# A change to a kernel

A Trainium2 kernel in raw Bass. Each change is traced through the code before it is run; then its result is given, and at the end why.

## The inputs

From the reference program:

~~~python
D_MODEL = 1024
BATCH = 1
SEQ = 1024
DEPTH = 1
PLE_DIM = 256
EPS = 1e-6
GLA_HEADS = 4
GLA_DK = 64
GLA_DV = 128
GLA_RANK = 16
GLA_TAU = 16.0
GLA_CHUNK = 64
GLA_WIDTH = GLA_HEADS * GLA_DV
NSA_HEADS = 8
NSA_KV_HEADS = 2
NSA_GROUP = NSA_HEADS // NSA_KV_HEADS
NSA_DH = 64
NSA_WIDTH = NSA_HEADS * NSA_DH
NSA_KVW = NSA_KV_HEADS * NSA_DH
CMP_LEN = 32
CMP_STRIDE = 16
CMP_HIDDEN = 2 * NSA_DH
SLC_BLOCK = 64
SLC_TOPN = 16
WINDOW = 512
Q_BLOCK = 128
N_BRANCH = 3
ROPE_THETA = 500000.0
ROPE_DIM = NSA_DH // 4
MIX_WIDTH = GLA_WIDTH + NSA_WIDTH
SPLIT_SIZES = [
    GLA_HEADS * GLA_DK,
    GLA_HEADS * GLA_DK,
    GLA_WIDTH,
    GLA_RANK,
    GLA_WIDTH,
    NSA_WIDTH,
    NSA_KVW, NSA_KVW,
    NSA_KVW, NSA_KVW,
    NSA_KVW, NSA_KVW,
    NSA_HEADS * N_BRANCH,
    NSA_WIDTH,
]
IN_WIDTH = int(sum(SPLIT_SIZES))
SPLIT_POINTS = [int(v) for v in np.cumsum(SPLIT_SIZES)[:-1]]
kernel_name = "hymba_gla_nsa_sandwich_ple"
_drawn_inputs = setup_inputs
def setup_inputs(seed: int = 0) -> dict:
    key = jax.random.key(seed)
    ks = jax.random.split(key, 24)
    f32 = jnp.float32
    def nrm(k, shape, scale):
        return jax.random.normal(k, shape, f32) * scale
    def gain(k, shape):
        return 1.0 + 0.01 * jax.random.normal(k, shape, f32)
    L = DEPTH
    return {
        "x": nrm(ks[0], (BATCH, SEQ, D_MODEL), 1.0),
        "p": nrm(ks[1], (DEPTH, BATCH, SEQ, PLE_DIM), 1.0),
        "pre_norm": gain(ks[2], (L, D_MODEL)),
        "w_in": nrm(ks[3], (L, D_MODEL, IN_WIDTH), D_MODEL ** -0.5),
        "gla_a_up": nrm(ks[4], (L, GLA_RANK, GLA_HEADS * GLA_DK), GLA_RANK ** -0.5),
        "gla_a_bias": nrm(ks[5], (L, GLA_HEADS * GLA_DK), 0.1),
        "gla_out_norm": gain(ks[6], (L, GLA_DV)),
        "cmp_pos_k": nrm(ks[7], (L, CMP_LEN, NSA_DH), 0.02),
        "cmp_w1_k": nrm(ks[8], (L, CMP_LEN * NSA_DH, CMP_HIDDEN), (CMP_LEN * NSA_DH) ** -0.5),
        "cmp_w2_k": nrm(ks[9], (L, CMP_HIDDEN, NSA_DH), CMP_HIDDEN ** -0.5),
        "cmp_pos_v": nrm(ks[10], (L, CMP_LEN, NSA_DH), 0.02),
        "cmp_w1_v": nrm(ks[11], (L, CMP_LEN * NSA_DH, CMP_HIDDEN), (CMP_LEN * NSA_DH) ** -0.5),
        "cmp_w2_v": nrm(ks[12], (L, CMP_HIDDEN, NSA_DH), CMP_HIDDEN ** -0.5),
        "w_out": nrm(ks[13], (L, MIX_WIDTH, D_MODEL), MIX_WIDTH ** -0.5),
        "post_norm": gain(ks[14], (L, D_MODEL)),
        "ple_proj": nrm(ks[15], (L, PLE_DIM, D_MODEL), PLE_DIM ** -0.5),
        "ple_gate": nrm(ks[16], (L, D_MODEL, D_MODEL), D_MODEL ** -0.5),
        "ple_norm": gain(ks[17], (L, D_MODEL)),
    }
def setup_inputs(seed=0):
    import zlib
    import numpy as np
    out = dict(_drawn_inputs(seed))
    spreads = {}
    factors = {'pre_norm': 4.432,
     'gla_out_norm': 46.924,
     'cmp_pos_k': 90.107,
     'cmp_pos_v': 157.159,
     'post_norm': 124.55,
     'ple_norm': 200.0,
     'gla_a_bias': 2.776}
    for name, (base, spread) in spreads.items():
        noise = np.random.default_rng([zlib.crc32(name.encode()), seed]).standard_normal(out[name].shape)
        drawn = base * np.exp(spread * noise) if base else spread * noise
        out[name] = __import__('jax').numpy.asarray(drawn.astype(out[name].dtype))
    for name, factor in factors.items():
        out[name] = (out[name] * factor).astype(out[name].dtype)
    return out
~~~

## The kernel

This version passes the check below. Parts that the changes do not touch are left out, as marked.

~~~python
from contextlib import ExitStack
import numpy as np
import concourse.bass as bass
from concourse import mybir
F32 = mybir.dt.float32
F32R = mybir.dt.float32r
BF16 = mybir.dt.bfloat16
U16 = mybir.dt.uint16
U32 = mybir.dt.uint32
ALU = mybir.AluOpType
ACT = mybir.ActivationFunctionType
P = 128
SEQ, DM = 1024, 1024
NT = SEQ // P
KD = DM // P
EPS = 1e-6
GH, GDK, GDV, RANK = 4, 64, 128, 16
NH, NKV, DH = 8, 2, 64
GRP = NH // NKV
CLEN, CSTR = 32, 16
NCMP = (SEQ - CLEN) // CSTR + 1
CROWS = SEQ // CSTR + NCMP
WINDOW = 512
WT = WINDOW // P + 1
ROT = DH // 4 // 2
THETA = 500000.0
PLE = 256
GQ, GK, GV_, GA, GZ_ = 0, 256, 512, 1024, 1040
NQ_, NKC, NKS, NG_, NZ_ = 1552, 2064, 2320, 2832, 2856
LEVELS = (2, 4, 8, 16, 32, 64, 128)
C_ID, C_COS, C_SIN, C_CCOS, C_CSIN, C_V31, C_HALF = 0, 128, 192, 256, 264, 272, 273
C_END = 274
M_SLC, M_WIN, M_CMP = 0, SEQ, SEQ + WT * P
M_END = M_CMP + NCMP + 7 * 8 + 1
def shape_constants():
# ... lines 36 to 49 left out
    k = np.arange(P)[None, :]
    low = 0xF14A
    m = np.zeros((P, M_END), np.uint16)
    m[:, SEQ - P:SEQ] = np.where(k <= q, 0, low)
    m[:, M_WIN:M_WIN + P] = np.where(k > q, 0, low)
    m[:, M_WIN + (WT - 1) * P:M_WIN + WT * P] = np.where(k <= q, 0, low)
    i = np.arange(M_END - M_CMP)[None, :] - 7 * 8
    m[:, M_CMP:] = np.where(i * CSTR + CLEN - 1 <= q, 0, low)
    j, t = np.arange(P)[:, None], np.arange(P)[None, :]
    g = np.zeros((P, len(LEVELS) + 1, P), np.float32)
    g[:, 0] = j == t
    for n, z in enumerate(LEVELS):
        g[:, n + 1] = (j // z == t // z) & (j % z < z // 2) & (t % z >= z // 2)
    return c, m, g.reshape(P, -1)
def chunk_plan():
    return [("gqk", True, KD, 8, 512), ("gv", False, KD, 8, 512), ("kv3", False, KD, 8, 512),
            ("nq", False, KD, 8, 512), ("ag", True, KD, 6, 304), ("gz", False, KD, 8, 512),
            ("nz", True, KD, 8, 512),
            ("wo0", False, KD, 8, 512), ("wo1", False, KD, 8, 512),
            ("pg0", False, KD, 8, 512), ("pg1", False, KD, 8, 512),
            ("pp0", False, PLE // P, 8, 512), ("pp1", False, PLE // P, 8, 512)]
def build_program(nc, a):
# ... lines 72 to 75 left out
    RAW, SPLIT = 3, 3
# ... lines 77 to 79 left out
    def region(kb):
        at = used[0]
        used[0] += int(kb * 1024)
        return at
    def sb(name, shape, dt, at):
        return nc.alloc_sbuf_tensor_at(name, shape, dt, offset=at)
    R1 = region(64)
    R2 = region(18)
    R3 = region(32)
    R4 = region(22)
# ... lines 90 to 98 left out
    GQK = sb("gla_qkT", [P, 4, SEQ], F32, R3)
    GV = sb("gla_v", [P, NT, 512], F32, R3 + 16384)
    KSW = sb("rot_keys", [P, NT, 4, DH], F32, R4)
    AG = sb("gate_rank_T", [P, SEQ], F32, R4 + 8192)
    SG = sb("sigmoid_tmp", [P, 2, 512], F32, R4 + 12288)
    RT = sb("rot_tmp", [P, 3, 512], F32, R4 + 16384)
    VS = sb("v_hi_lo", [P, NT, 2, NKV, P], F32R, R5)
    XN = sb("x_tok", [P, NT, DM], F32, R6)
    NQ = sb("nsa_q", [P, NT, NH, DH], F32, R6)
    DC = sb("cmp_in", [P, 2, NKV, SEQ], F32, R6 + 16384)
    NZ = sb("nsa_zT", [P, 4, SEQ], F32, R6 + 16384)
    W1 = sb("cmp_w1", [P, 2, 16, P], F32, R7)
    GZ = sb("gla_z", [P, NT, 512], F32, R7)
    small = [R8]
    def sm(name, shape, dt=F32, size=4):
        n = size
        for s in shape[1:]:
            n *= s
        at = small[0]
        small[0] += (n + 31) // 32 * 32
        assert small[0] <= R8 + int(7.8 * 1024)
        return sb(name, shape, dt, at)
    CT = sm("consts", [P, C_END])
    gpre = sm("pre_gain", [P, KD])
    st = sm("stats", [P, 3, 8])
    GT = sm("gates", [P, NT, NH, 3])
    VC = sm("vc_hi_lo", [P, NKV, P], F32R)
    KCN = sm("kc_tok", [P, NKV, DH])
    NM = sm("neg_max", [P, 4 * 48])
    SU = sm("exp_sum", [P, 4 * 48])
    RG = sm("gate_over_sum", [P, 4 * 48])
    ident = CT[:, C_ID:C_ID + P]
    W2 = sm("cmp_w2", [P, 2, DH])
    PB = sm("cmp_pos", [P, 2, 16])
    HC = sb("cmp_h", [P, 2, P], F32, R6 + 16384)
    HCT = sb("cmp_hT", [P, 2, 128], F32, R6 + 17408)
    SC = sb("cmp_sig", [P, 2, P], F32, R6 + 18432 + 0)
    GAU = sb("gla_a_up", [P, 256], F32, R4 + 20480)
    GGN = sb("gla_gain", [P, GDV], F32, R4 + 21504)
    GBI = sb("gla_bias", [P, 2], F32, R4 + 22016)
    XB = sb("gla_x", [P, 2, 2, SEQ], F32, R1)
    GB = sb("gla_b", [P, 2, SEQ], F32, R1 + 16384)
    QTI = sb("gla_q_dec", [P, 2, SEQ], F32, R1 + 24576)
    KTI = sb("gla_k_dec", [P, 2, SEQ], F32, R1 + 32768)
    KTN = sb("gla_k_dec_tok", [P, NT, 256], F32, R1 + 40960)
    ATT = sb("gla_att", [P, NT, GH, P], F32, R1 + 49152)
    OG = sb("gla_o", [P, NT, 512], F32, R1)
    GM = sb("gla_masks", [P, 8, P], F32, R2)
    ONE = sb("gla_ones", [P, P], F32, R2 + 4096)
    GS = sb("gla_state", [P, 2, 2, P], F32, R2 + 4608)
    GBL = sb("gla_decay_last", [P, 2, NT], F32, R2 + 6656)
    GSS = sb("gla_ss", [P, 3, NT * GH], F32, R2 + 6784)
    GSQ = sb("gla_sq", [P, GH, P], F32, R2 + 8192)
    QS = sb("qT_hi_lo", [P, NH, SEQ], F32R, R1)
    K1 = sb("kT_hi_hi", [P, 4, SEQ], F32R, R1 + 32768)
    K2 = sb("kT_lo_lo", [P, 4, SEQ], F32R, R1 + 49152)
    PSL = sb("p_slc", [P, 2, GRP, SEQ], F32, R3)
    PWN = sb("p_win", [P, 2, GRP, WT * P], F32, R4)
    PCM = sb("p_cmp", [P, 2, GRP, 64], F32, R4 + 20480)
    PTh = sb("pT_hi", [P, 4, 512], F32R, R2)
    PTl = sb("pT_lo", [P, 4, 512], F32R, R2 + 8192)
    KC1 = sb("kcT_hi_hi", [P, NKV, 64], F32R, R2 + 16384)
    KC2 = sb("kcT_lo_lo", [P, NKV, 64], F32R, R2 + 16896)
    MK = sb("masks", [P, M_END], U16, R6)
    OB = sb("o_low_half", [64, 512], F32, R6 + 4096)
    OT = sb("o_sum", [P, 2, P], F32, R6 + 6144)
# ... lines 165 to 168 left out
    H = sb("h_tok", [P, NT, DM], F32, R1 + 32768)
    MIX = sb("mixed", [P, NT, DM], F32, R3)
    GPO = sb("post_gain", [P, DM], F32, R4)
    GPL = sb("ple_gain", [P, DM], F32, R4 + 4096)
    TMP = sb("out_tmp", [P, 2, DM], F32, R4 + 8192)
    HTh = sb("hT_hi", [P, KD, SEQ], F32R, R1)
    HTl = sb("hT_lo", [P, KD, SEQ], F32R, R6)
    GATE = sb("ple_gate_e", [P, NT, DM], F32, R3)
    PR = sb("p_tok", [P, NT, PLE], F32, R5)
    pTh = sb("pT_ple_hi", [P, 2, SEQ], F32R, R7)
    pTl = sb("pT_ple_lo", [P, 2, SEQ], F32R, R7 + 8192)
    PSUM = ctx.enter_context(nc.psum_tensor("psum", [P, 8, 512], F32))
    def bank(i):
        return PSUM[:, i, :]
    def sem(name):
        return ctx.enter_context(nc.semaphore(name))
# ... lines 185 to 191 left out
    s_bank = sem("bank_done")
    s_eva, s_evd = sem("bank_read_act"), sem("bank_read_dve")
    s_sig, s_vhi, s_gain = sem("sigmoid_made"), sem("v_hi_made"), sem("gla_z_gained")
    s_d, s_p, s_a = sem("dve_chain"), sem("pool_chain"), sem("act_chain")
    s_cmp, s_csig, s_ch, s_cht, s_chc, s_cout, s_cvh, s_cend = (
        sem("cmp_hidden"), sem("cmp_sigmoid"), sem("cmp_silu"), sem("cmp_turned"),
        sem("cmp_hT"), sem("cmp_out"), sem("cmp_v_hi"), sem("cmp_end"))
    s_pow = sem("pool_mean")
    s_gm, s_mk, s_h, s_pin, s_gn = sem("gla_masks_in"), sem("masks_in"), sem("x_again_in"), sem("p_in"), sem("gains_in")
    s_la, s_z, s_sp, s_b = sem("gla_rank_up"), sem("gla_z_made"), sem("gla_softplus"), sem("gla_b_made")
    s_dec_d, s_dec_e, s_dec_x = sem("decay_diff"), sem("decay_exp"), sem("decay_mul")
    s_lv, s_cp = sem("level_scores"), sem("level_taken")
    s_kt, s_ktn, s_ds, s_st, s_o, s_og = (
        sem("k_turned"), sem("k_tok"), sem("state_add"), sem("state_new"), sem("gla_out"), sem("gla_out_read"))
    s_oss, s_orms, s_gend = sem("gla_sumsq"), sem("gla_rms"), sem("gla_end")
    s_qtr, s_qhi, s_qlo = sem("qk_turned"), sem("qk_hi"), sem("qk_lo")
    s_qk, s_ttr, s_exp, s_rg, s_norm = (
        sem("scores"), sem("scores_masked"), sem("probs"), sem("gate_over_sum"), sem("probs_scaled"))
    s_normd, s_norma = sem("probs_scaled_dve"), sem("probs_scaled_act")
    s_pt, s_phi, s_plo, s_pv = sem("probs_turned"), sem("pT_hi_made"), sem("pT_lo_made"), sem("pv_done")
    s_ob, s_oev, s_nend = sem("o_half_copied"), sem("o_read"), sem("nsa_tile_end")
# ... lines 213 to 219 left out
    def reader(c, b):
        name = chunks[c][0]
        if name in plain:
            return "A" if b % 2 == 0 else "D"
        if name == "ag":
            return "A" if b in (0, 1, 2, 4) else "D"
        return "A" if name in ("pg0", "pg1") else "D"
# ... lines 227 to 229 left out
    for c, b in order:
        e = reader(c, b)
        n_read[e] += 1
        read_count[c, b] = n_read[e]
    def wait_read(eng, c, b):
        eng.wait_ge(s_eva if reader(c, b) == "A" else s_evd, read_count[c, b])
    def wait_chunk_read(eng, c, upto=None):
        last = {reader(c, b): b for b in range(chunks[c][3])}
        for b in last.values():
            wait_read(eng, c, b)
    piece = [(c, k) for c in range(len(chunks)) for k in range(chunks[c][2])]
    used_count = []
    for c, k in piece:
        used_count.append((used_count[-1] if used_count else 0) + (k < chunks[c][2] - 1))
    def wait_used(eng, i):
        c, k = piece[i]
        if k < chunks[c][2] - 1:
            eng.wait_ge(s_wused, used_count[i])
        else:
            eng.wait_ge(s_bank, bank0[c + 1])
    def raw_count(i):
        return sum(16 * (3 if chunks[piece[j][0]][0] == "ag" else 1) for j in range(i % RAW, i + 1, RAW))
    def halves(ap, z, first):
        v = ap.rearrange("p c (n z) -> p (c n) z", z=z)
        return v[:, :, 0:z // 2] if first else v[:, :, z // 2:z]
    qorder = [t for i in range(NT // 2) for t in (i, NT - 1 - i)]
    FP = 1000
    TRING, ORING = 2, 2
    steps = [(kv, qt, br) for kv in range(NKV) for qt in qorder for br in range(3)]
    def span(qt, br):
        if br == 0:
            return 0, NCMP
        n = qt + 1 if br == 1 else min(qt + 1, WT)
        return (qt + 1 - n) * P, n * P
    units = []
# ... lines 265 to 270 left out
    def whole(u):
        return u % FP == FP - 1
    def lows(u):
        return sum(not whole(v) for v in range(u + 1))
    def attention_timeline():
        ops, after = {}, {}
# ... lines 277 to 334 left out
    def probs(s):
        kv, qt, br = steps[s]
        return (PCM, PSL, PWN)[br][:, (s // 3) % 2]
    def spread(copy, b):
        n, half = divmod(b - 2, 2)
        ps, t0 = bank(b), half * 512
        for kv in range(NKV):
            src = ps[64 * kv:64 * kv + 64]
            copy(DC[0:64, n, kv, t0:t0 + 512], src)
            ins = copy(DC[64:128, n, kv, t0:t0 + 511], src[:, 1:512]) if t0 == 0 else \
                copy(DC[64:128, n, kv, t0 - 1:t0 + 511], src)
        return ins
    block = ctx.enter_context(nc.Block())
    @block.sync
    def _(sp):
        sp.dma_start(CT[:], a["consts"]).then_inc(s_const, 16)
        sp.dma_start(gpre[:], a["pre_norm"][0].rearrange("(k p) -> p k", p=P),
                     allow_slow_non_contiguous=True).then_inc(s_const, 16)
        for t in range(NT):
            sp.dma_start(XN[:, t], a["x"][0, t * P:(t + 1) * P, :]).then_inc(s_x[t], 16)
        def load_piece(i):
            c, k = piece[i]
            name = chunks[c][0]
            if i >= RAW:
                sp.wait_ge(s_wlo, i - RAW + 1)
            dst, s_in = raw[:, i % RAW], s_raw[i % RAW]
            rows = slice(k * P, (k + 1) * P)
            w = a["w_in"][0]
            if name == "ag":
                sp.dma_start(dst[:, 0:24], w[rows, NG_:NG_ + 24]).then_inc(s_in, 16)
                sp.dma_start(dst[:, 32:48], w[rows, GA:GA + RANK]).then_inc(s_in, 16)
                sp.dma_start(dst[:, 48:304], w[rows, NKC:NKC + 256]).then_inc(s_in, 16)
                return
            if name[:2] in ("wo", "pg", "pp"):
                w = {"wo": a["w_out"], "pg": a["ple_gate"], "pp": a["ple_proj"]}[name[:2]][0]
                col = 512 * int(name[2])
            else:
                col = {"gqk": GQ, "gv": GV_, "kv3": NKS, "nq": NQ_, "gz": GZ_, "nz": NZ_}[name]
            sp.dma_start(dst, w[rows, col:col + 512]).then_inc(s_in, 16)
        for i in range(piece0[1]):
            load_piece(i)
        for n, (w1, w2, pe) in enumerate((("cmp_w1_k", "cmp_w2_k", "cmp_pos_k"),
                                          ("cmp_w1_v", "cmp_w2_v", "cmp_pos_v"))):
            for l in range(16):
                sp.dma_start(W1[:, n, l], a[w1][0, l * P:(l + 1) * P, :]).then_inc(s_small, 16)
            sp.dma_start(W2[:, n], a[w2][0]).then_inc(s_small, 16)
            sp.dma_start(PB[:, n], a[pe][0].rearrange("(l a) d -> (a d) l", a=2),
                         allow_slow_non_contiguous=True).then_inc(s_small, 16)
        sp.dma_start(GAU[32:32 + RANK, :], a["gla_a_up"][0]).then_inc(s_small, 16)
        sp.dma_start(GBI[:], a["gla_a_bias"][0].rearrange("(c p) -> p c", p=P),
                     allow_slow_non_contiguous=True).then_inc(s_small, 16)
        sp.dma_start(GGN[:], a["gla_out_norm"][0].partition_broadcast(P)).then_inc(s_small, 16)
        for i in range(piece0[1], piece0[cidx["wo0"]]):
            load_piece(i)
        wait_used(sp, piece0[cidx["wo0"]] - 1)
        sp.dma_start(GM[:], a["gla_masks"].rearrange("p (l j) -> p l j", l=8)).then_inc(s_gm, 16)
        sp.wait_ge(s_qtr, 8)
        sp.dma_start(MK[:], a["masks"]).then_inc(s_mk, 16)
        sp.wait_ge(s_pv, len(units))
        for i in range(piece0[cidx["wo0"]], piece0[cidx["wo0"]] + RAW):
            load_piece(i)
        for t in range(NT):
            sp.dma_start(H[:, t], a["x"][0, t * P:(t + 1) * P, :]).then_inc(s_h, 16)
        sp.dma_start(GPO[:], a["post_norm"][0].partition_broadcast(P)).then_inc(s_gn, 16)
        sp.dma_start(GPL[:], a["ple_norm"][0].partition_broadcast(P)).then_inc(s_gn, 16)
        sp.dma_start(PR[:], a["p"][0, 0].rearrange("(t p) d -> p t d", p=P)).then_inc(s_pin, 16)
        for i in range(piece0[cidx["wo0"]] + RAW, len(piece)):
            load_piece(i)
        for t in range(NT):
            sp.wait_ge(s_eo, t + 1)
            sp.dma_start(a["out"][0, t * P:(t + 1) * P, :], H[:, t]).then_inc(s_out, 16)
        sp.wait_ge(s_out, 16 * NT)
    @block.tensor
    def _(pe):
# ... lines 409 to 451 left out
        def xt(k):
            return XTh[:, k], XTl[:, k]
# ... lines 454 to 481 left out
        pe.wait_ge(s_cend, 1)
        project("gz", xt)
        project("nz", xt)
        wait_chunk_read(pe, cidx["nz"])
        for ct in range(2):
            for half in range(2):
                pe.matmul(bank(ct * 2 + half), GAU[32:32 + RANK, ct * P:(ct + 1) * P],
                          AG[32:32 + RANK, half * 512:half * 512 + 512],
                          start=True, stop=True).then_inc(s_la, 1)
        for lev in range(8):
            for t in range(NT):
                u = lev * NT + t
                if u == 0:
                    pe.wait_ge(s_z, 4)
                if u >= 4:
                    pe.wait_ge(s_cp, u - 3)
                if t == 0 and lev >= 1:
                    pe.wait_ge(s_dec_x, 2 * lev)
                for h in range(GH):
                    r = slice(64 * (h % 2), 64 * (h % 2) + 64)
                    ct, ts = h // 2, slice(t * P, (t + 1) * P)
                    if lev == 0:
                        lhs, rhs = GQK[r, 2 + ct, ts], GQK[r, ct, ts]
                    else:
                        z = LEVELS[lev - 1]
                        lhs = XB[r, (lev - 1) % 2, ct, ts]
                        rhs = lhs.rearrange("p (n z) -> p n z", z=z)[:, :, z // 2:z]
                    w = P // 2 if lev else P
                    mm = pe.matmul(bank(u % 4 * 2 + h % 2)[:, ct * w:(ct + 1) * w], lhs, rhs,
                                   start=True, stop=True)
                mm.then_inc(s_lv, 1)
        pe.wait_ge(s_cp, 64)
        pe.wait_ge(s_p, 2)
        for w in range(4):
            for i in range(4):
                t, ct = 2 * w + i // 2, i % 2
                mm = pe.transpose(bank(w)[:, i * P:(i + 1) * P], KTI[:, ct, t * P:(t + 1) * P], ident)
            mm.then_inc(s_kt, 1)
        pe.wait_ge(s_ktn, 4)
        for t in range(NT):
            if t < NT - 1:
# ... lines 523 to 527 left out
                mm.then_inc(s_ds, 1)
            if t >= 2:
                pe.wait_ge(s_og, t - 1)
            if t >= 1:
                pe.wait_ge(s_st, t)
            for h in range(GH):
                ct, par = h // 2, h % 2
                r = slice(64 * par, 64 * par + 64)
                out = bank(4 + 2 * (t % 2) + par)[:, ct * P:(ct + 1) * P]
                mm = pe.matmul(out, ATT[:, t, par * 2 + ct], GV[:, t, h * P:(h + 1) * P],
                               start=True, stop=(t == 0))
                if t:
                    mm = pe.matmul(out, QTI[r, ct, t * P:(t + 1) * P], GS[r, t % 2, ct],
                                   start=False, stop=True)
            mm.then_inc(s_o, 1)
        pe.wait_ge(s_og, NT)
        pe.wait_ge(s_gend, NT)
        for u in range(13):
            if u >= 8:
# ... lines 547 to 579 left out
        def tile_made(u):
            if whole(u):
                pe.wait_ge(s_phi, u + 1)
            else:
                pe.wait_ge(s_plo, lows(u))
# ... lines 585 to 597 left out
        def values(u):
# ... lines 599 to 608 left out
            if whole(u):
                pe.matmul(bank(6 + j % ORING), v.bitcast(F32), PTh[0:n, u % 4].bitcast(F32),
                          start=first, stop=last).then_inc(s_pv, 1)
                return
            pe.matmul(bank(6 + j % ORING), v, PTh[0:n, u % 4], start=first, stop=False)
            pe.matmul(bank(6 + j % ORING), v, PTl[0:n, u % 4], start=False, stop=last).then_inc(s_pv, 1)
        for kind, n in timeline:
            if kind == "score":
# ... lines 617 to 629 left out
        def mixed(k):
            return (MGh[:, k], MGl[:, k]) if k < 4 else (MNh[:, k - 4], MNl[:, k - 4])
# ... lines 632 to 656 left out
    def _(act):
        chain = [0]
        def link(ins):
            chain[0] += 1
            ins.then_inc(s_a, 1)
            act.wait_ge(s_a, chain[0])
# ... lines 663 to 666 left out
        def split_hi(i):
            c, k = piece[i]
            w = chunks[c][4]
            act.wait_ge(s_raw[i % RAW], raw_count(i))
            if i >= SPLIT:
                wait_used(act, i - SPLIT)
            act.activation(Wh[:, i % SPLIT, 0:w], raw[:, i % RAW, 0:w], ACT.Copy).then_inc(s_whi, 1)
# ... lines 674 to 725 left out
        def chunk_work(c, start):
            for k in range(start, chunks[c][2]):
                split_hi(piece0[c] + k)
                if k == 1 and c > 0 and chunks[c - 1][0] not in ("ag", "nz"):
                    read_out(c - 1)
# ... lines 731 to 741 left out
        read_out(cidx["nz"])
        act.wait_ge(s_z, 4)
        link(act.activation(XB[:, 0], GB[:], ACT.Abs))
        link(act.activation(XB[:, 0], XB[:, 0], ACT.Exp, scale=-1.0))
        act.activation(XB[:, 0], XB[:, 0], ACT.Ln, bias=1.0).then_inc(s_sp, 1)
        act.wait_ge(s_b, 1)
        act.activation(QTI[:], GB[:], ACT.Exp, scale=1.0 / 16).then_inc(s_dec_e, 1)
        act.activation(GBL[:], GB[:].rearrange("p c (t j) -> p c t j", j=P)[:, :, :, P - 1], ACT.Exp,
                       scale=1.0 / 16)
        act.wait_ge(s_dec_d, 1)
        act.activation(KTI[:], KTI[:], ACT.Exp, scale=1.0 / 16).then_inc(s_dec_e, 1)
        for lev, z in enumerate(LEVELS):
            x = XB[:, lev % 2]
            act.wait_ge(s_dec_d, lev + 2)
            act.activation(halves(x, z, True), halves(x, z, True), ACT.Exp, scale=-1.0 / 16)
            act.activation(halves(x, z, False), halves(x, z, False), ACT.Exp, scale=1.0 / 16).then_inc(s_dec_e, 1)
        for w in range(4):
            act.wait_ge(s_kt, w + 1)
            act.activation(KTN[:, 2 * w:2 * w + 2].rearrange("p t c -> p (t c)"), bank(w),
                           ACT.Copy).then_inc(s_ktn, 1)
        for t in range(NT):
            act.wait_ge(s_o, t + 1)
            b = 4 + 2 * (t % 2)
            link(act.activation(OG[:, t].rearrange("p (c r d) -> p r c d", c=2, r=2),
                                PSUM[:, b:b + 2, 0:256].rearrange("p r (c d) -> p r c d", c=2), ACT.Copy))
            for h in range(GH):
                ins = act.activation(GSQ[:, h], OG[:, t, h * P:(h + 1) * P], ACT.Square,
                                     accum_out=GSS[:, 0, t * GH + h:t * GH + h + 1])
            ins.then_inc(s_og, 1)
        for u in range(13):
            act.wait_ge(s_qtr, u + 1)
            cols = slice(u % 2 * 512, u % 2 * 512 + 512)
            for par in range(2):
                ps = bank(u % 8)[64 * par:64 * par + 64]
                if u < 8:
                    ins = act.activation(QS[0:64, u // 2 * 2 + par, cols], ps, ACT.Copy)
# ... lines 778 to 784 left out
        def exponent(n):
            s, g = divmod(n, GRP)
            kv, qt, br = steps[s]
            nk = span(qt, br)[1]
            act.wait_ge(s_ttr, n + 1)
            act.activation(probs(s)[:, g, 0:nk], probs(s)[:, g, 0:nk], ACT.Exp, bias=NM[:, n:n + 1],
                           scale=-1.0, accum_out=SU[:, n:n + 1]).then_inc(s_exp, 1)
        def tile_hi(u):
            s, i = units[u]
            n = min(P, span(*steps[s][1:])[1])
            act.wait_ge(s_pt, u + 1)
            if u >= 4:
                act.wait_ge(s_pv, u - 3)
            out = PTh[0:n, u % 4]
            act.activation(out.bitcast(F32) if whole(u) else out, bank(4 + u % TRING)[0:n],
                           ACT.Copy).then_inc(s_phi, 1)
        def output_half(j):
            act.wait_ge(s_pv, first_unit[3 * (j + 1)])
            if j:
                act.wait_ge(s_oev, j)
            act.activation(OB[:], bank(6 + j % ORING)[64:128], ACT.Copy).then_inc(s_ob, 1)
        def scale_act(n):
            s, g = divmod(n, GRP)
            nk = span(*steps[s][1:])[1]
            act.wait_ge(s_rg, s + 1)
            x = probs(s)[:, g, 0:nk]
            act.activation(x, x, ACT.Copy, scale=RG[:, n:n + 1]).then_inc(s_norma, 1)
# ... lines 812 to 844 left out
    def _(pool):
        chain = [0]
        def link(ins):
            chain[0] += 1
            ins.then_inc(s_p, 1)
            pool.wait_ge(s_p, chain[0])
        def inverse_rms(mean_eps, out, total, n, width, done):
            pool.tensor_scalar(mean_eps, total, 1.0 / n, EPS, ALU.mult, ALU.add).then_inc(s_pow, 1)
            pow_count[0] += 1
            pool.wait_ge(s_pow, pow_count[0])
            pool.tensor_tensor(out, mean_eps, CT[:, C_HALF:C_HALF + 1].to_broadcast([P, width]),
                               ALU.pow).then_inc(done, 1)
        pow_count = [0]
        pool.wait_ge(s_const, 32)
        pool.wait_ge(s_a, NT // 2)
        pool.wait_ge(s_ssq_d, 4)
        inverse_rms(st[:, 1], st[:, 2], st[:, 0], DM, NT, s_rms)
        def split_lo(i):
            c, k = piece[i]
            w = chunks[c][4]
            pool.wait_ge(s_whi, i + 1)
            pool.tensor_tensor(Wl[:, i % SPLIT, 0:w], raw[:, i % RAW, 0:w],
                               Wh[:, i % SPLIT, 0:w].bitcast(F32), ALU.subtract).then_inc(s_wlo, 1)
        for i in range(piece0[cidx["nz"]] + 2):
            split_lo(i)
        pool.wait_ge(s_small, 16 * 39)
        for t in range(NT):
            wait_read(pool, cidx["gz"], t)
            pool.tensor_tensor(GZ[:, t].rearrange("p (h d) -> p h d", h=GH),
                               GZ[:, t].rearrange("p (h d) -> p h d", h=GH),
                               GGN[:].unsqueeze(1).to_broadcast([P, GH, GDV]), ALU.mult).then_inc(s_gain, 1)
            if t < 6:
                split_lo(piece0[cidx["nz"]] + 2 + t)
        pool.wait_ge(s_dec_e, 1)
        pool.tensor_tensor(QTI[:], QTI[:], GQK[:, 0:2], ALU.mult).then_inc(s_p, 1)
        pool.wait_ge(s_dec_e, 2)
        pool.tensor_tensor(KTI[:], KTI[:], GQK[:, 2:4], ALU.mult).then_inc(s_p, 1)
        chain[0] += 2
        for lev, z in enumerate(LEVELS):
            x = XB[:, lev % 2]
            pool.wait_ge(s_dec_e, lev + 3)
            for first, src in ((True, GQK[:, 2:4]), (False, GQK[:, 0:2])):
                pool.tensor_tensor(halves(x, z, first), halves(x, z, first), halves(src, z, first),
                                   ALU.mult).then_inc(s_dec_x, 1)
        pool.wait_ge(s_og, NT)
        inverse_rms(GSS[:, 1], GSS[:, 2], GSS[:, 0], GDV, NT * GH, s_orms)
        for n in [n for kind, n in timeline if kind == "scaleP"]:
            s, g = divmod(n, GRP)
            nk = span(*steps[s][1:])[1]
            pool.wait_ge(s_rg, s + 1)
            pool.tensor_scalar(probs(s)[:, g, 0:nk], probs(s)[:, g, 0:nk], RG[:, n:n + 1], None,
                               ALU.mult).then_inc(s_norm, 1)
        for i in range(piece0[cidx["wo0"]], piece0[cidx["pg0"]] + 2):
            split_lo(i)
        pool.wait_ge(s_hss, NT)
        inverse_rms(st[:, 1], st[:, 2], st[:, 0], DM, NT, s_hr)
        for t in range(NT):
            pool.wait_ge(s_hm, t + 1)
            pool.wait_ge(s_h, 16 * NT)
            pool.tensor_tensor(H[:, t], H[:, t], TMP[:, t % 2], ALU.add).then_inc(s_hh, 1)
        for i in range(piece0[cidx["pg0"]] + 2, len(piece)):
            split_lo(i)
        pool.wait_ge(s_ess, NT)
        inverse_rms(st[:, 1], st[:, 2], st[:, 0], DM, NT, s_er)
        for t in range(NT):
            pool.wait_ge(s_em, t + 1)
            pool.tensor_tensor(H[:, t], H[:, t], TMP[:, t % 2], ALU.add).then_inc(s_eo, 1)
    @block.vector
    def _(dve):
        chain = [0]
        def link(ins):
            chain[0] += 1
            ins.then_inc(s_d, 1)
            dve.wait_ge(s_d, chain[0])
        dve.wait_ge(s_const, 32)
        for t in range(1, NT, 2):
# ... lines 921 to 923 left out
            dve.tensor_tensor_reduce(GV[:, 0:2].rearrange("p a b -> p (a b)"), XN[:, t], XN[:, t], 1.0, 0.0,
                                     ALU.mult, ALU.add, st[:, 0, t:t + 1]).then_inc(s_ssq_d, 1)
        dve.wait_ge(s_rms, 1)
        for t in range(NT):
            dve.wait_ge(s_x[t], 16)
            dve.tensor_scalar(XN[:, t], XN[:, t], st[:, 2, t:t + 1], None, ALU.mult).then_inc(s_xn, 1)
        for u in range(2 * KD):
            half, k = divmod(u, KD)
            cols = slice(half * 512, half * 512 + 512)
            dve.wait_ge(s_xhi, u + 1)
            dve.scalar_tensor_tensor(XTl[:, k, cols], bank(u % 8), gpre[:, k:k + 1],
                                     XTh[:, k, cols].bitcast(F32), ALU.mult, ALU.subtract).then_inc(s_xlo, 1)
        def read_out(c):
            name = chunks[c][0]
            for b in range(chunks[c][3]):
# ... lines 939 to 942 left out
                if name in plain:
                    dve.wait_ge(s_bank, done)
                    if name == "gqk":
                        out = GQK[:, b // 2, b % 2 * 512:b % 2 * 512 + 512]
                        if b < 4:
                            dve.tensor_scalar(out, ps, GDK ** -0.5, None, ALU.mult).then_inc(s_evd, 1)
                            continue
                    elif name == "gv":
# ... lines 951 to 964 left out
                elif name in ("gz", "nz"):
                    dve.wait_ge(s_sig, b + 1 + (8 if name == "nz" else 0))
                    out = GZ[:, b] if name == "gz" else NZ[:, b // 2, b % 2 * 512:b % 2 * 512 + 512]
                    dve.tensor_tensor(out, ps, SG[:, b % 2], ALU.mult).then_inc(s_evd, 1)
                elif name in ("pp0", "pp1"):
                    dve.wait_ge(s_bank, done)
                    col = 512 * int(name[2])
                    g = GATE[:, b, col:col + 512]
                    dve.tensor_tensor(g, ps, g, ALU.mult).then_inc(s_evd, 1)
        def rotate(x, cos, sin, n):
            x1, x2 = x[..., 0:ROT], x[..., ROT:2 * ROT]
            t1, t2 = RT[0:n, 0], RT[0:n, 1]
            sh = list(x1.shape)
            def like(t):
                size = 1
                for d in sh[1:]:
                    size *= d
                t = t[:, 0:size]
                return t.rearrange("p (a b c) -> p a b c", a=sh[1], b=sh[2]) if len(sh) == 4 \
                    else t.rearrange("p (a c) -> p a c", a=sh[1])
            t1, t2 = like(t1), like(t2)
            dve.tensor_tensor(t1, x1, sin, ALU.mult)
            link(dve.tensor_tensor(t2, x2, sin, ALU.mult))
            dve.tensor_tensor(x1, x1, cos, ALU.mult)
            link(dve.tensor_tensor(x2, x2, cos, ALU.mult))
            dve.tensor_tensor(x1, x1, t2, ALU.subtract)
            link(dve.tensor_tensor(x2, x2, t1, ALU.add))
        def tables(w):
            sh = [P, NT, w, ROT]
            cos = CT[:, C_COS:C_COS + NT * ROT].rearrange("p (t r) -> p t r", t=NT)
            sin = CT[:, C_SIN:C_SIN + NT * ROT].rearrange("p (t r) -> p t r", t=NT)
            return cos.unsqueeze(2).to_broadcast(sh), sin.unsqueeze(2).to_broadcast(sh)
        for c in range(cidx["wo0"]):
# ... lines 998 to 1004 left out
            elif name == "ag":
# ... lines 1006 to 1011 left out
                dve.tensor_scalar(GT[:, 0, :, 0], GT[:, 0, :, 0], CT[:, C_V31:C_V31 + 1], None,
                                  ALU.mult).then_inc(s_ch, 1)
                dve.wait_ge(s_cht, 1)
                for n in range(2):
                    ins = dve.tensor_copy(HCT[:, n, 0:CROWS], bank(6 + n)[:, 0:CROWS])
                ins.then_inc(s_chc, 1)
                dve.wait_ge(s_cout, 1)
                link(dve.tensor_copy(KCN[0:NCMP].rearrange("p c d -> p (c d)"), bank(6)[0:NCMP, 0:P]))
                dve.wait_ge(s_cvh, 1)
                dve.tensor_tensor(VC[0:NCMP, :, DH:P], bank(7)[0:NCMP, 0:P].rearrange("p (c d) -> p c d", c=2),
                                  VC[0:NCMP, :, 0:DH].bitcast(F32), ALU.subtract).then_inc(s_cend, 1)
                sh = [NCMP, NKV, ROT]
                rotate(KCN[0:NCMP], CT[0:NCMP, C_CCOS:C_CCOS + ROT].unsqueeze(1).to_broadcast(sh),
                       CT[0:NCMP, C_CSIN:C_CSIN + ROT].unsqueeze(1).to_broadcast(sh), NCMP)
        wait_used(dve, piece0[cidx["wo0"]] - 1)
        dve.memset(ATT[:].rearrange("p t h q -> p (t h q)"), 0.0)
        dve.memset(ONE[:], 1.0)
        for i in range(4):
            ct, half = divmod(i, 2)
            dve.wait_ge(s_la, i + 1)
            dve.tensor_scalar(GB[:, ct, half * 512:half * 512 + 512], bank(i), GBI[:, ct:ct + 1], None,
                              ALU.add).then_inc(s_z, 1)
        dve.wait_ge(s_sp, 1)
        link(dve.scalar_tensor_tensor(XB[:, 1], GB[:], 0.0, XB[:, 0], ALU.min, ALU.subtract))
        for ct in range(2):
            for t in range(NT):
                ts = slice(t * P, (t + 1) * P)
                ins = dve.tensor_tensor_scan(GB[:, ct, ts], ONE[:], XB[:, 1, ct, ts], 0.0, ALU.mult, ALU.add)
        ins.then_inc(s_b, 1)
        dve.wait_ge(s_b, 1)
        b3 = GB[:].rearrange("p c (t j) -> p (c t) j", j=P)
        dve.tensor_tensor(KTI[:].rearrange("p c (t j) -> p (c t) j", j=P),
                          b3[:, :, P - 1:P].to_broadcast([P, 2 * NT, P]), b3, ALU.subtract).then_inc(s_dec_d, 1)
        def level_diff(lev):
            z = LEVELS[lev]
            if lev >= 2:
                dve.wait_ge(s_lv, NT * lev)
            b2 = GB[:].rearrange("p c (n z) -> p (c n) z", z=z)
            dve.tensor_tensor(XB[:, lev % 2].rearrange("p c (n z) -> p (c n) z", z=z), b2,
                              b2[:, :, z // 2 - 1:z // 2].to_broadcast([P, 2 * SEQ // z, z]),
                              ALU.subtract).then_inc(s_dec_d, 1)
        dve.wait_ge(s_gm, 16)
        level_diff(0)
        level_diff(1)
        for lev in range(8):
            for t in range(NT):
                u = lev * NT + t
                dve.wait_ge(s_lv, u + 1)
                b = u % 4 * 2
                for par in range(2):
                    att, mask = ATT[:, t, 2 * par:2 * par + 2], GM[:, lev].bitcast(U32)
                    if lev:
                        z = LEVELS[lev - 1]
                        att = att.rearrange("p c (n z) -> p c n z", z=z)[:, :, :, z // 2:z]
                        mask = mask.rearrange("p (n z) -> p n z", z=z)[:, :, z // 2:z]
                        mask = mask.unsqueeze(1).to_broadcast([P, 2, P // z, z // 2])
                        src = PSUM[:, b + par, 0:P].rearrange("p (c n z) -> p c n z", c=2, z=z // 2)
                    else:
                        mask = mask.unsqueeze(1).to_broadcast([P, 2, P])
                        src = PSUM[:, b + par, 0:2 * P].rearrange("p (c q) -> p c q", c=2)
                    ins = dve.copy_predicated(att, mask, src)
                ins.then_inc(s_cp, 1)
            if 1 <= lev < 6:
                level_diff(lev + 1)
        for t in range(NT - 1):
            dve.wait_ge(s_ds, t + 1)
            if t:
                dve.wait_ge(s_o, t)
                dve.wait_ge(s_st, t)
            for ct in range(2):
                for par in range(2):
                    r = slice(64 * par, 64 * par + 64)
                    new, add = GS[r, (t + 1) % 2, ct], bank(2 * (t % 2) + ct)[r, par * P:(par + 1) * P]
# ... lines 1085 to 1121 left out
        def mask_max(n):
            s, g = divmod(n, GRP)
            kv, qt, br = steps[s]
            nk = span(qt, br)[1]
            m0 = {0: M_CMP + 7 * 8 - 8 * qt, 1: SEQ - nk, 2: M_WIN + WT * P - nk}[br]
            dve.wait_ge(s_qk, n + 1)
            if g == 0 and s >= 6:
                dve.wait_ge(s_pt, first_unit[s - 5])
            ps = PSUM[:, n % 2 * 2:n % 2 * 2 + 2].rearrange("p a b -> p (a b)")[:, 0:nk]
            dve.tensor_tensor_reduce(probs(s)[:, g, 0:nk], ps, MK[:, m0:m0 + nk].bitcast(BF16),
                                     -(DH ** -0.5), 3.0e38, ALU.add, ALU.min,
                                     NM[:, n:n + 1]).then_inc(s_ttr, 1)
        def gate_over_sum(s):
            kv, qt, br = steps[s]
            n = slice(GRP * s, GRP * s + GRP)
            dve.wait_ge(s_exp, GRP * (s + 1))
            link(dve.reciprocal(RG[:, n], SU[:, n]))
            dve.tensor_tensor(RG[:, n], RG[:, n], GT[:, qt, kv * GRP:(kv + 1) * GRP, br],
                              ALU.mult).then_inc(s_rg, 1)
        def scale_dve(n):
            s, g = divmod(n, GRP)
            nk = span(*steps[s][1:])[1]
            dve.wait_ge(s_rg, s + 1)
            x = probs(s)[:, g, 0:nk]
            dve.tensor_scalar(x, x, RG[:, n:n + 1], None, ALU.mult).then_inc(s_normd, 1)
        def tile_lo(u):
            s, i = units[u]
            n = min(P, span(*steps[s][1:])[1])
            dve.wait_ge(s_phi, u + 1)
            dve.tensor_tensor(PTl[0:n, u % 4], bank(4 + u % TRING)[0:n], PTh[0:n, u % 4].bitcast(F32),
                              ALU.subtract).then_inc(s_plo, 1)
        def output_tile(j):
            kv, qt, _ = steps[3 * j]
            dve.wait_ge(s_ob, j + 1)
            o = bank(6 + j % ORING)[0:64].rearrange("p (a r q) -> p a r q", a=2, r=2)
            ob = OB[:].rearrange("p (a r q) -> p a r q", a=2, r=2)
            for par in range(2):
                ins = dve.tensor_tensor(OT[64 * par:64 * par + 64], o[:, :, par], ob[:, :, par], ALU.add)
            ins.then_inc(s_oev, 1)
            dve.wait_ge(s_oev, j + 1)
            z = NZ[:, 2 * kv:2 * kv + 2, qt * P:(qt + 1) * P]
            dve.tensor_tensor(z, z, OT[:], ALU.mult).then_inc(s_nend, 1)
# ... lines 1164 to 1185 left out
        def sum_squares(x, t, done):
            if t >= 2:
                dve.wait_ge(done, t - 1)
            dve.tensor_tensor_reduce(TMP[:, t % 2], x, x, 1.0, 0.0, ALU.mult, ALU.add,
                                     st[:, 0, t:t + 1]).then_inc(done, 1)
# ... lines 1191 to 1222 left out
_INS = ["x", "p", "pre_norm", "w_in", "gla_a_up", "gla_a_bias", "gla_out_norm", "cmp_pos_k", "cmp_w1_k",
        "cmp_w2_k", "cmp_pos_v", "cmp_w1_v", "cmp_w2_v", "w_out", "post_norm", "ple_proj", "ple_gate",
        "ple_norm"]
def kernel(**inputs):
# ... lines 1227 to 1234 left out
    for n, v in named.items():
        arrays[f"in_{n}"] = v
        aps[n] = nc.dram_tensor(f"in_{n}", v.shape, _mybir.dt.from_np(v.dtype), kind="ExternalInput").ap()
    aps["out"] = nc.dram_tensor("out_0", (1, SEQ, DM), _mybir.dt.float32, kind="ExternalOutput").ap()
# ... lines 1239 to 1242 left out
~~~

## The check

Each version is built for the chip and then run in the instruction-level simulator with its race detector on. The run must end, and the outputs must be finite and agree with the reference within bounds. A version can fail by a data race, a semaphore race, a deadlock, NaN or inf, wrong values, a read of memory that it has not written, or a refusal by the build. The simulator fills memory that was never written with NaN and refuses most reads of bytes that still belong to an earlier tile.

## Change 1, to the kernel above

~~~diff
--- before.py
+++ after.py
@@ -56,10 +56,9 @@
     i = np.arange(M_END - M_CMP)[None, :] - 7 * 8
     m[:, M_CMP:] = np.where(i * CSTR + CLEN - 1 <= q, 0, low)
     j, t = np.arange(P)[:, None], np.arange(P)[None, :]
-    g = np.zeros((P, len(LEVELS) + 1, P), np.float32)
-    g[:, 0] = j == t
+    g = np.zeros((P, len(LEVELS), P), np.float32)
     for n, z in enumerate(LEVELS):
-        g[:, n + 1] = (j // z == t // z) & (j % z < z // 2) & (t % z >= z // 2)
+        g[:, n] = (j // z == t // z) & (j % z < z // 2) & (t % z >= z // 2)
     return c, m, g.reshape(P, -1)
 def chunk_plan():
     return [("gqk", True, KD, 8, 512), ("gv", False, KD, 8, 512), ("kv3", False, KD, 8, 512),
@@ -143,12 +142,15 @@
     KTN = sb("gla_k_dec_tok", [P, NT, 256], F32, R1 + 40960)
     ATT = sb("gla_att", [P, NT, GH, P], F32, R1 + 49152)
     OG = sb("gla_o", [P, NT, 512], F32, R1)
-    GM = sb("gla_masks", [P, 8, P], F32, R2)
+    QP = [sb(f"gla_q_pairs{i}", [P, 2, NT, 2, P // 2], F32, at) for i, at in enumerate((R2 + 10240, R4 + 12288))]
+    GM = sb("gla_masks", [P, len(LEVELS), P], F32, R2)
+    HS = sb("gla_head_rows", [P, 2], F32, R2 + 9600)
+    DG = sb("gla_diag", [P, NT, GH], F32, R2 + 9728)
     ONE = sb("gla_ones", [P, P], F32, R2 + 4096)
     GS = sb("gla_state", [P, 2, 2, P], F32, R2 + 4608)
     GBL = sb("gla_decay_last", [P, 2, NT], F32, R2 + 6656)
     GSS = sb("gla_ss", [P, 3, NT * GH], F32, R2 + 6784)
-    GSQ = sb("gla_sq", [P, GH, P], F32, R2 + 8192)
+    GSQ = sb("gla_sq", [P, GH, P], F32, R2 + 10240)
     QS = sb("qT_hi_lo", [P, NH, SEQ], F32R, R1)
     K1 = sb("kT_hi_hi", [P, 4, SEQ], F32R, R1 + 32768)
     K2 = sb("kT_lo_lo", [P, 4, SEQ], F32R, R1 + 49152)
@@ -198,8 +200,9 @@
         sem("cmp_hT"), sem("cmp_out"), sem("cmp_v_hi"), sem("cmp_end"))
     s_pow = sem("pool_mean")
     s_gm, s_mk, s_h, s_pin, s_gn = sem("gla_masks_in"), sem("masks_in"), sem("x_again_in"), sem("p_in"), sem("gains_in")
-    s_la, s_z, s_sp, s_b = sem("gla_rank_up"), sem("gla_z_made"), sem("gla_softplus"), sem("gla_b_made")
+    s_hs, s_la, s_z, s_sp, s_b = sem("head_rows_zeroed"), sem("gla_rank_up"), sem("gla_z_made"), sem("gla_softplus"), sem("gla_b_made")
     s_dec_d, s_dec_e, s_dec_x = sem("decay_diff"), sem("decay_exp"), sem("decay_mul")
+    s_qpz, s_dec_q, s_prod, s_diag = sem("q_pairs_zeroed"), sem("decay_mul_odd"), sem("qk_products"), sem("diagonal")
     s_lv, s_cp = sem("level_scores"), sem("level_taken")
     s_kt, s_ktn, s_ds, s_st, s_o, s_og = (
         sem("k_turned"), sem("k_tok"), sem("state_add"), sem("state_new"), sem("gla_out"), sem("gla_out_read"))
@@ -252,6 +255,12 @@
     def halves(ap, z, first):
         v = ap.rearrange("p c (n z) -> p (c n) z", z=z)
         return v[:, :, 0:z // 2] if first else v[:, :, z // 2:z]
+    def decay_queries(eng, lev, par):
+        z, r = LEVELS[lev], slice(64 * par, 64 * par + 64)
+        def second(ap):
+            return ap.rearrange("p c (t n z) -> p (c t) n z", z=z, t=NT)[:, :, :, z // 2:z]
+        out = QP[lev % 2][r].rearrange("p c t r (n z) -> p (c t) r n z", z=z // 2)[:, :, par]
+        return eng.tensor_tensor(out, second(XB[r, lev % 2]), second(GQK[r, 0:2]), ALU.mult)
     qorder = [t for i in range(NT // 2) for t in (i, NT - 1 - i)]
     FP = 1000
     TRING, ORING = 2, 2
@@ -387,7 +396,7 @@
         for i in range(piece0[1], piece0[cidx["wo0"]]):
             load_piece(i)
         wait_used(sp, piece0[cidx["wo0"]] - 1)
-        sp.dma_start(GM[:], a["gla_masks"].rearrange("p (l j) -> p l j", l=8)).then_inc(s_gm, 16)
+        sp.dma_start(GM[:], a["gla_masks"].rearrange("p (l j) -> p l j", j=P)).then_inc(s_gm, 16)
         sp.wait_ge(s_qtr, 8)
         sp.dma_start(MK[:], a["masks"]).then_inc(s_mk, 16)
         sp.wait_ge(s_pv, len(units))
@@ -488,29 +497,26 @@
                 pe.matmul(bank(ct * 2 + half), GAU[32:32 + RANK, ct * P:(ct + 1) * P],
                           AG[32:32 + RANK, half * 512:half * 512 + 512],
                           start=True, stop=True).then_inc(s_la, 1)
-        for lev in range(8):
+        pe.wait_ge(s_prod, 1)
+        pe.wait_ge(s_z, 4)
+        for t in range(NT):
+            for ct in range(2):
+                mm = pe.matmul(bank(7)[:, t * GH + 2 * ct:t * GH + 2 * ct + 2],
+                               ATT[:].rearrange("p t h q -> p (t h q)")[:, ct * SEQ + t * P:ct * SEQ + (t + 1) * P],
+                               HS[:], start=True, stop=True)
+        mm.then_inc(s_diag, 1)
+        for lev in range(len(LEVELS)):
+            pe.wait_ge(s_dec_x, 2 * lev + 2)
+            pe.wait_ge(s_dec_q, lev + 1)
             for t in range(NT):
                 u = lev * NT + t
-                if u == 0:
-                    pe.wait_ge(s_z, 4)
-                if u >= 4:
-                    pe.wait_ge(s_cp, u - 3)
-                if t == 0 and lev >= 1:
-                    pe.wait_ge(s_dec_x, 2 * lev)
-                for h in range(GH):
-                    r = slice(64 * (h % 2), 64 * (h % 2) + 64)
-                    ct, ts = h // 2, slice(t * P, (t + 1) * P)
-                    if lev == 0:
-                        lhs, rhs = GQK[r, 2 + ct, ts], GQK[r, ct, ts]
-                    else:
-                        z = LEVELS[lev - 1]
-                        lhs = XB[r, (lev - 1) % 2, ct, ts]
-                        rhs = lhs.rearrange("p (n z) -> p n z", z=z)[:, :, z // 2:z]
-                    w = P // 2 if lev else P
-                    mm = pe.matmul(bank(u % 4 * 2 + h % 2)[:, ct * w:(ct + 1) * w], lhs, rhs,
-                                   start=True, stop=True)
+                if u >= 7:
+                    pe.wait_ge(s_cp, u - 6)
+                for ct in range(2):
+                    mm = pe.matmul(bank(u % 7)[:, ct * P:(ct + 1) * P], XB[:, lev % 2, ct, t * P:(t + 1) * P],
+                                   QP[lev % 2][:, ct, t].rearrange("p r j -> p (r j)"), start=True, stop=True)
                 mm.then_inc(s_lv, 1)
-        pe.wait_ge(s_cp, 64)
+        pe.wait_ge(s_cp, NT * len(LEVELS))
         pe.wait_ge(s_p, 2)
         for w in range(4):
             for i in range(4):
@@ -534,7 +540,7 @@
                 ct, par = h // 2, h % 2
                 r = slice(64 * par, 64 * par + 64)
                 out = bank(4 + 2 * (t % 2) + par)[:, ct * P:(ct + 1) * P]
-                mm = pe.matmul(out, ATT[:, t, par * 2 + ct], GV[:, t, h * P:(h + 1) * P],
+                mm = pe.matmul(out, ATT[:, t, h], GV[:, t, h * P:(h + 1) * P],
                                start=True, stop=(t == 0))
                 if t:
                     mm = pe.matmul(out, QTI[r, ct, t * P:(t + 1) * P], GS[r, t % 2, ct],
@@ -883,9 +889,11 @@
         for lev, z in enumerate(LEVELS):
             x = XB[:, lev % 2]
             pool.wait_ge(s_dec_e, lev + 3)
-            for first, src in ((True, GQK[:, 2:4]), (False, GQK[:, 0:2])):
-                pool.tensor_tensor(halves(x, z, first), halves(x, z, first), halves(src, z, first),
-                                   ALU.mult).then_inc(s_dec_x, 1)
+            pool.tensor_tensor(halves(x, z, True), halves(x, z, True), halves(GQK[:, 2:4], z, True),
+                               ALU.mult).then_inc(s_dec_x, 1)
+            if lev == 0:
+                pool.wait_ge(s_qpz, 1)
+            decay_queries(pool, lev, 0).then_inc(s_dec_x, 1)
         pool.wait_ge(s_og, NT)
         inverse_rms(GSS[:, 1], GSS[:, 2], GSS[:, 0], GDV, NT * GH, s_orms)
         for n in [n for kind, n in timeline if kind == "scaleP"]:
@@ -1024,8 +1032,18 @@
                 rotate(KCN[0:NCMP], CT[0:NCMP, C_CCOS:C_CCOS + ROT].unsqueeze(1).to_broadcast(sh),
                        CT[0:NCMP, C_CSIN:C_CSIN + ROT].unsqueeze(1).to_broadcast(sh), NCMP)
         wait_used(dve, piece0[cidx["wo0"]] - 1)
-        dve.memset(ATT[:].rearrange("p t h q -> p (t h q)"), 0.0)
         dve.memset(ONE[:], 1.0)
+        for i in range(2):
+            dve.memset(HS[:, i:i + 1], 0.0).then_inc(s_hs, 1)
+        dve.wait_ge(s_hs, 2)
+        for i in range(2):
+            dve.memset(HS[64 * i:64 * i + 64, i:i + 1], 1.0)
+        dve.tensor_tensor(ATT[:].rearrange("p t h q -> p (t h q)")[:, 0:2 * SEQ],
+                          GQK[:, 0:2].rearrange("p c t -> p (c t)"),
+                          GQK[:, 2:4].rearrange("p c t -> p (c t)"), ALU.mult).then_inc(s_prod, 1)
+        for i in range(2):
+            ins = dve.memset(QP[i][:].rearrange("p c t r j -> p (c t r j)"), 0.0)
+        ins.then_inc(s_qpz, 1)
         for i in range(4):
             ct, half = divmod(i, 2)
             dve.wait_ge(s_la, i + 1)
@@ -1045,7 +1063,7 @@
         def level_diff(lev):
             z = LEVELS[lev]
             if lev >= 2:
-                dve.wait_ge(s_lv, NT * lev)
+                dve.wait_ge(s_lv, NT * (lev - 1))
             b2 = GB[:].rearrange("p c (n z) -> p (c n) z", z=z)
             dve.tensor_tensor(XB[:, lev % 2].rearrange("p c (n z) -> p (c n) z", z=z), b2,
                               b2[:, :, z // 2 - 1:z // 2].to_broadcast([P, 2 * SEQ // z, z]),
@@ -1053,26 +1071,29 @@
         dve.wait_ge(s_gm, 16)
         level_diff(0)
         level_diff(1)
-        for lev in range(8):
+        dve.wait_ge(s_qpz, 1)
+        dve.wait_ge(s_dec_e, 3)
+        decay_queries(dve, 0, 1).then_inc(s_dec_q, 1)
+        dve.wait_ge(s_diag, 1)
+        link(dve.tensor_copy(DG[:].rearrange("p t h -> p (t h)"), bank(7)[:, 0:NT * GH]))
+        for t in range(NT):
+            link(dve.tensor_tensor(ATT[:, t], ident.unsqueeze(1).to_broadcast([P, GH, P]),
+                                   DG[:, t].unsqueeze(2).to_broadcast([P, GH, P]), ALU.mult))
+        for lev, z in enumerate(LEVELS):
+            if lev + 1 < len(LEVELS):
+                dve.wait_ge(s_dec_e, lev + 4)
+                decay_queries(dve, lev + 1, 1).then_inc(s_dec_q, 1)
+            mask = GM[:, lev].bitcast(U32).rearrange("p (n z) -> p n z", z=z)[:, :, z // 2:z]
             for t in range(NT):
                 u = lev * NT + t
                 dve.wait_ge(s_lv, u + 1)
-                b = u % 4 * 2
-                for par in range(2):
-                    att, mask = ATT[:, t, 2 * par:2 * par + 2], GM[:, lev].bitcast(U32)
-                    if lev:
-                        z = LEVELS[lev - 1]
-                        att = att.rearrange("p c (n z) -> p c n z", z=z)[:, :, :, z // 2:z]
-                        mask = mask.rearrange("p (n z) -> p n z", z=z)[:, :, z // 2:z]
-                        mask = mask.unsqueeze(1).to_broadcast([P, 2, P // z, z // 2])
-                        src = PSUM[:, b + par, 0:P].rearrange("p (c n z) -> p c n z", c=2, z=z // 2)
-                    else:
-                        mask = mask.unsqueeze(1).to_broadcast([P, 2, P])
-                        src = PSUM[:, b + par, 0:2 * P].rearrange("p (c q) -> p c q", c=2)
-                    ins = dve.copy_predicated(att, mask, src)
-                ins.then_inc(s_cp, 1)
-            if 1 <= lev < 6:
-                level_diff(lev + 1)
+                dve.copy_predicated(
+                    ATT[:, t].rearrange("p h (n z) -> p h n z", z=z)[:, :, :, z // 2:z],
+                    mask.unsqueeze(1).to_broadcast([P, GH, P // z, z // 2]),
+                    bank(u % 7)[:, 0:GH * P // 2].rearrange("p (h n z) -> p h n z", h=GH, z=z // 2)
+                ).then_inc(s_cp, 1)
+            if lev + 2 < len(LEVELS):
+                level_diff(lev + 2)
         for t in range(NT - 1):
             dve.wait_ge(s_ds, t + 1)
             if t:
~~~

### Trace

**Step 1. The hunks, in order.**
- `shape_constants`: the identity plane of `g` goes, and level n now sits at index n. It has 7 planes of 128.
- Buffers: `QP[0]` at R2+10240, `QP[1]` at R4+12288, `GM` with 7 planes, `HS` at R2+9600, `DG` at R2+9728, `GSQ` moved to R2+10240.
- Semaphores: `s_hs`, `s_qpz`, `s_dec_q`, `s_prod`, `s_diag` are added.
- `decay_queries`: XB second halves times q, written into one head's half of `QP`.
- Sync: the `GM` load is rearranged by `j=P`.
- Tensor: diagonal matmuls into bank 7; seven levels in banks `u % 7`; final wait of 56 on `s_cp`; `ATT[:, t, h]` in the output.
- Pool: the second-half product becomes `decay_queries(pool, lev, 0)`.
- Vector: the ATT memset goes; HS, products and QP zeros come; `level_diff` waits one level less; diagonal and level loops are rewritten.

**Step 2. Space and aliasing in R2.** `QP` takes 2·8·2·64·4 = 8192 bytes, so `QP[0]` covers 10240 to 18432, exactly the 18 KiB end of R2. `GM` takes 3584 and ends below `ONE` at 4096. `GSS` ends at 7168, `HS` at 9608, `DG` at 9856. `GSQ` shares bytes with `QP[0]`: ACT writes it after `act.wait_ge(s_o, t + 1)`, and PE reached those outputs only after `s_cp` 56, which follows every level matmul. KC1 and KC2 lie inside `QP[0]` as well, and their source transposes follow `s_og` and `s_gend`. Earlier weight pieces are covered by `wait_used(dve, piece0[cidx["wo0"]] - 1)`, a wait on the final nz matmuls.

**Step 3. Does `QP[1]` destroy something live in R4?** 12288 to 20480 covers `SG` and the first two planes of `RT`; `GAU` starts at 20480 and is untouched. SG's last use is the DVE `read_out` of nz, behind `s_sig`, and RT is used by DVE alone in `rotate`. Both are earlier on the DVE queue than the HS memsets, and DVE waits for those with `dve.wait_ge(s_hs, 2)` before the QP memset. The old writer on ACT is ordered by `s_sig`. PWN reuses these bytes only in attention, after PE has passed all `s_dec_x` and `s_dec_q` waits.

**Step 4. GQK now read by DVE for the products: who wrote it?** Even blocks come from ACT, odd from DVE, and no `s_eva` wait is printed in front of the product. Bank reuse supplies the order: PE must wait for a gqk bank's reader before a later chunk overwrites that bank, and DVE has waited for the last nz matmul. `project` is left out, but `wait_read` serves that purpose. The output, the first 2048 elements of ATT, lies in R1, whose older readers were PE projections already complete.

**Step 5. HS and the diagonal.** Two column memsets raise `s_hs` to 2, DVE waits, then rows 0:64 of column 0 and 64:128 of column 1 become 1. No inc is on the ones, but the product behind them on DVE's strict FIFO carries `s_prod`. PE waits `s_prod` 1 and `s_z` 4, so la's banks 0 to 3 have been read.

For t=0, ct=0 the output is columns 0:2 of bank 7; t=3, ct=1 gives 14:16; t=7, ct=1 gives 30:32. All 32 are written. Each has `start=True`; per the Trainium skill's PSUM page, the first-matmul flag clears bits, not data, so the earlier columns survive, and nothing accumulates. Bank 7 was freed by `wait_chunk_read(pe, cidx["nz"])`.

Column t·4+2ct+r is head 2ct+r, matching `DG[:, t, h]`. ATT then gets identity times DG over all 8 tiles, so no byte is left unwritten. DVE overwrites the products only after `s_diag`. DG and each ATT write are linked.

**Step 6. Shapes of `decay_queries`.** For z=2, `second` gives [64, 16, 64, 1]; for z=128, [64, 16, 1, 64]. `out` merges c (stride 1024) with t (stride 128) and picks `par`, giving the same shapes. Three free dimensions are also those of the `rotate` operands. DVE's two SBUF inputs both start at partition 64, so the quadrant hang named by the Trainium skill's VectorE page does not arise. Pool writes rows 0:64 of r=0, DVE rows 64:128 of r=1; the other quadrants of QP stay zero from the memset. Thus the 128-row contraction picks one head per 64 columns.

**Step 7. Values.** The stationary XB keeps bare decays in second-half tokens. They yield rows j in the second half, which the mask excludes. Is any infinite? The difference is b minus the reference, exponentiated with the sign that makes both halves at most 1, so zero times them is zero. Bank columns are (ct, r, n, z/2), i.e. h then second-half queries, as the `copy_predicated` source is viewed. Plane lev of GM is `LEVELS[lev]`. Diagonal plus seven levels cover j ≤ t once.

**Step 8. Level handshake counts.** `s_dec_d` is 1 for KTI and lev+2 per level; `s_dec_e` is lev+3 per level. DVE waits 3 for level 0 and lev+4 for level lev+1.
- lev=0: level_diff(0) and (1) are issued before the `s_dec_e` waits, so ACT can reach 3 and 4. Pool gives `s_dec_x` 2, DVE `s_dec_q` 1; PE starts.
- lev=3: DVE needs `s_dec_e` 7, from level 4, whose diff ended iteration 2.
- lev=6: no further product; PE waits `s_dec_x` 14 and `s_dec_q` 7, both reached.

Bank reuse: u=7 takes bank 0 with `s_cp` 1; u=30 takes bank 2 with 24, and u=23 is the 24th; u=55 takes bank 6 with 49, and u=48 is the 49th. No cycle. Each new semaphore has one incrementing engine.

**Step 9. Overwrites of the two rings.** `level_diff(2)` waits `s_lv` 8, all of level 0, which used XB[0]; `level_diff(6)` waits 40, through level 4. Pool's reads of that half precede `s_dec_x`, on which PE waited. DVE writes QP for lev+1 after reading level lev−1's last bank, so PE is done with that buffer. Pool's write for lev follows ACT's exponent, hence `level_diff(lev)` and `s_lv` 8(lev−1): level lev−2 complete. First Pool write waits `s_qpz`; the DVE one does too.

**Step 10. Pool and DVE on one XB level at once.** Pool writes first halves in place while DVE reads second halves of rows 64:128. At z=2 the elements alternate, but no byte is shared. Both only read GQK.

**Step 11. Same-queue neighbours and the removed block.** Successive `copy_predicated` on one ATT tile are 8 units apart, and `s_lv` for u+8 implies `s_cp` at least u+2, so the earlier one finished. Later transposes use banks 0 to 3 after `s_cp` 56. The old `s_cp` 64 wait is replaced; no printed wait retains an old count. `kernel` and the rest of `shape_constants` are left out, though the DRAM shape is taken from `v.shape`.

**Step 12. Weighing.** No fault has been met. The riskiest new access is the cross-engine refill of `QP[lev % 2]`; Pool's side closes with `dve.wait_ge(s_lv, NT * (lev - 1))` and DVE's with `dve.wait_ge(s_lv, u + 1)`. Residual doubt lies in the interleaved XB access and the unseen lines. The forecast is that the version passes.

Verdict before the run: it passes the check (chance of passing: 87 in 100).

### Result

The version passed the check.

## Why change 1 passed

A near version failed with a data race:

~~~text
RaceCondition: Serialization hazard (Pool instruction with Q7 core 4 reading SBUF partitions 64-79 then Pool instruction with Q7 core 0 reading SBUF partitions 64-79): the earlier instruction is Pool instruction #74 and engine Pool is only synchronized with Pool instructions through #69 when the current instruction issues; two Q7 cores both reading, or both writing, the same 16 SBUF partitions at the same time can corrupt data and hang the Pool engine (seen on trn2 hardware). Make the Pool engine wait for the earlier instruction's completion before it issues the current one.
Earlier instruction:
[cut]
~~~

From that version to this one (the hunks that bear on the fault; 3 others are left out):

~~~diff
--- before.py
+++ after.py
@@ -894,5 +894,5 @@
             if lev == 0:
                 pool.wait_ge(s_qpz, 1)
-            decay_queries(pool, lev, 1).then_inc(s_dec_x, 1)
+            decay_queries(pool, lev, 0).then_inc(s_dec_x, 1)
         pool.wait_ge(s_og, NT)
         inverse_rms(GSS[:, 1], GSS[:, 2], GSS[:, 0], GDV, NT * GH, s_orms)
@@ -1074,5 +1074,5 @@
         dve.wait_ge(s_qpz, 1)
         dve.wait_ge(s_dec_e, 3)
-        decay_queries(dve, 0, 0).then_inc(s_dec_q, 1)
+        decay_queries(dve, 0, 1).then_inc(s_dec_q, 1)
         dve.wait_ge(s_diag, 1)
         link(dve.tensor_copy(DG[:].rearrange("p t h -> p (t h)"), bank(7)[:, 0:NT * GH]))
@@ -1083,5 +1083,5 @@
             if lev + 1 < len(LEVELS):
                 dve.wait_ge(s_dec_e, lev + 4)
-                decay_queries(dve, lev + 1, 0).then_inc(s_dec_q, 1)
+                decay_queries(dve, lev + 1, 1).then_inc(s_dec_q, 1)
             mask = GM[:, lev].bitcast(U32).rearrange("p (n z) -> p n z", z=z)[:, :, z // 2:z]
             for t in range(NT):
~~~

The place most easily broken is Pool's own queue. In each level a full 128-partition `pool.tensor_tensor(halves(x, z, True), ...)` is followed, without a wait on its completion, by `decay_queries`, which covers 64 partitions chosen by `par`. The deciding rule comes from the message: two Q7 cores may not read, or both write, the same 16 partitions unless Pool waits between. Cores are counted from the operand's start partition.

`decay_queries(pool, lev, 0)` keeps it right. `slice(64 * par, 64 * par + 64)` becomes 0:64, so core 0 has 0-15 and core 3 has 48-63, as in the full-width neighbours before and after. A core then meets only its own partitions.

The near version had `decay_queries(pool, lev, 1)`, rows 64:128. Counted from 64, core 0 reads 64-79, which core 4 reads in an instruction starting at 0. That is the message's core 4 then core 0. The likely pair is the first-half product and `decay_queries`; the level is not named. `pool.wait_ge(s_qpz, 1)` and the `s_dec_e` waits do not wait for that product. The half starting at 64 now goes to DVE, `decay_queries(dve, lev + 1, 1)`, which has no Q7 cores.

The trace in hindsight. The deciding check is missing: step 6 notes "Pool writes rows 0:64 of r=0" but asks about quadrants only for DVE, and step 10 sets Pool against DVE, never Pool against its preceding Pool instruction. So the pass was forecast without closing the risk that the near run exposed. Recounted sound: bank waits 1, 24 and 49, `s_lv` 8 and 40, 56 units, `QP[0]` ending at 18432. Step 4 rested on the left-out `project`, and step 5 took the HS ones as finished from DVE's FIFO; the pass settles both for the simulator, along with step 12's interleaved XB access. A chip was not run.

To carry over. When a change puts a Pool compute instruction on a partition slice next to full-width Pool instructions, count the Q7 cores from each operand's start partition and look for a completion wait wherever two different cores get the same 16 partitions.
